# A change to a kernel

A Trainium2 kernel in raw Bass. Each change is traced through the code before it is run; then its result is given, and at the end why.

## The inputs

From the reference program:

~~~python
D_MODEL = 1024
BATCH = 1
SEQ = 512
DEPTH = 1
C_CONV = 512
CONV_WIDTH = 31
RW_HEADS = 8
RW_HEAD_DIM = 64
RW_WIDTH = RW_HEADS * RW_HEAD_DIM
LORA_W = 32
LORA_A = 32
LORA_G = 96
N_BRANCH = 2
PK_HEADS = 8
PK_DIM = 256
PK_HALF = PK_DIM // 2
N_KEYS = 128
N_EXPERTS = N_KEYS * N_KEYS
PK_TOPK = 16
EXPERT_BLOCK = 128
NORM_EPS = 1e-6
LN_EPS = 1e-5
GN_EPS = 64e-5
COL_CONV = 2 * C_CONV
COL_RKV = 3 * RW_WIDTH
COL_LORA = LORA_W + LORA_A + LORA_G
COL_GATE = N_BRANCH * D_MODEL
D_IN = COL_CONV + COL_RKV + COL_LORA + COL_GATE
kernel_name = 'hybrid_conv_rwkv7_peer_block'
_drawn_inputs = setup_inputs
def setup_inputs(seed: int = 0) -> dict:
    key = jax.random.key(seed)
    ks = jax.random.split(key, 40)
    f32 = jnp.float32
    L = DEPTH
    def nrm(k, shape, std):
        return jax.random.normal(k, shape, f32) * std
    def ones_noise(k, shape, base=1.0):
        return base + 0.05 * jax.random.normal(k, shape, f32)
    return {
        'x': jax.random.normal(ks[0], (BATCH, SEQ, D_MODEL), f32),
        'norm_mix_g': ones_noise(ks[1], (L, D_MODEL)),
        'w_in': nrm(ks[2], (L, D_MODEL, D_IN), D_MODEL ** -0.5),
        'conv_dw': nrm(ks[3], (L, CONV_WIDTH, C_CONV), CONV_WIDTH ** -0.5),
        'conv_dw_b': nrm(ks[4], (L, C_CONV), 0.02),
        'conv_ln_g': ones_noise(ks[5], (L, C_CONV)),
        'conv_ln_b': nrm(ks[6], (L, C_CONV), 0.02),
        'conv_pw': nrm(ks[7], (L, C_CONV, D_MODEL), C_CONV ** -0.5),
        'conv_pw_b': nrm(ks[8], (L, D_MODEL), 0.02),
        'rw_mu': jax.random.uniform(ks[9], (L, COL_RKV + COL_LORA), f32),
        'rw_w0': jax.random.uniform(ks[10], (L, RW_WIDTH), f32, -5.0, -1.0),
        'rw_w2': nrm(ks[11], (L, LORA_W, RW_WIDTH), 0.3 * LORA_W ** -0.5),
        'rw_a0': nrm(ks[12], (L, RW_WIDTH), 0.1),
        'rw_a2': nrm(ks[13], (L, LORA_A, RW_WIDTH), LORA_A ** -0.5),
        'rw_g2': nrm(ks[14], (L, LORA_G, RW_WIDTH), LORA_G ** -0.5),
        'rw_k_k': ones_noise(ks[15], (L, RW_WIDTH), 0.85),
        'rw_k_a': ones_noise(ks[16], (L, RW_WIDTH)),
        'rw_r_k': nrm(ks[17], (L, RW_HEADS, RW_HEAD_DIM), 0.1),
        'rw_gn_g': ones_noise(ks[18], (L, RW_WIDTH)),
        'rw_gn_b': nrm(ks[19], (L, RW_WIDTH), 0.02),
        'rw_w_o': nrm(ks[20], (L, RW_WIDTH, D_MODEL), RW_WIDTH ** -0.5),
        'w_out': nrm(ks[21], (L, D_MODEL, D_MODEL), D_MODEL ** -0.5),
        'norm_ffn_g': ones_noise(ks[22], (L, D_MODEL)),
        'peer_wq': nrm(ks[23], (L, D_MODEL, PK_HEADS * PK_DIM), D_MODEL ** -0.5),
        'peer_keys': nrm(ks[24], (L, PK_HEADS, 2, N_KEYS, PK_HALF), PK_HALF ** -0.5),
        'peer_u': nrm(ks[25], (L, N_EXPERTS, D_MODEL), D_MODEL ** -0.5),
        'peer_v': nrm(ks[26], (L, N_EXPERTS, D_MODEL), 0.25),
        'norm_f_g': ones_noise(ks[27], (D_MODEL,)),
    }
def setup_inputs(seed=0):
    import zlib
    import numpy as np
    out = dict(_drawn_inputs(seed))
    spreads = {}
    factors = {'conv_dw_b': 3.136,
     'conv_ln_b': 4.842,
     'conv_pw_b': 3.677,
     'rw_w2': 5.589,
     'rw_a0': 3.529,
     'rw_k_k': 12.095,
     'rw_gn_g': 3.119,
     'rw_gn_b': 15.329,
     'conv_ln_g': 3.101,
     'norm_ffn_g': 3.207}
    for name, (base, spread) in spreads.items():
        noise = np.random.default_rng([zlib.crc32(name.encode()), seed]).standard_normal(out[name].shape)
        drawn = base * np.exp(spread * noise) if base else spread * noise
        out[name] = __import__('jax').numpy.asarray(drawn.astype(out[name].dtype))
    for name, factor in factors.items():
        out[name] = (out[name] * factor).astype(out[name].dtype)
    return out
~~~

## The kernel

This version passes the check below. Parts that the changes do not touch are left out, as marked.

~~~python
from contextlib import ExitStack
import numpy as np
import concourse.bass as bass
from concourse import mybir
F32 = mybir.dt.float32
F32R = mybir.dt.float32r
U32 = mybir.dt.uint32
ALU = mybir.AluOpType
ACT = mybir.ActivationFunctionType
AX = mybir.AxisListType
P = 128
D, T = 1024, 512
DC = D // P
CB = 512 // P
TAPS = 31
HEADS, HD = 8, 64
CHUNK = 64
TT = T // P
# ... lines 19 to 27 stand in the diff
VOFF = {}
_o = 0
for _n, _c in VEC:
    VOFF[_n] = _o
    _o += _c
NVEC = _o
W_RKV, W_CONV, W_MIX, W_OUT, W_Q = 0, 12, 20, 44, 52
NW = 68
WRAW, WSPL = 4, 2
MIX_ORDER = [("a", 0), ("b", 0), ("a", 1), ("b", 1)]
for _d in range(DC):
    MIX_ORDER += [("p", _d)] + ([("a", _d + 2), ("b", _d + 2)] if _d + 2 < DC else [])
G = 4
# ... lines 41 to 46 left out
def build(nc, xT, consts, reset, vecs, wlora, wall, w2a2, g2, keysT, uT, v_tab, w_dram, g_dram, yT):
    def at(name, kb, shape, dt=F32):
        return nc.alloc_sbuf_tensor_at(name, shape, dt, offset=16512 + int(kb * KB))
    cst = at("cst", 0, [P, NCONST, P])
# ... lines 51 to 80 left out
    kh = at("kh", 101, [P, 2, CB, P])
    rt = at("rt", 105, [P, 2, CB, P])
    be = at("be", 109, [P, 2, CB, P])
    ke = at("ke", 113, [P, 2, CB, P])
    ld = at("ld", 117, [P, CB, P])
    ep = at("ep", 119, [P, CB, P])
    em = at("em", 121, [P, CB, P])
    ex = at("ex", 123, [P, CB, P])
    aa = at("aa", 125, [P, CB, P])
    kn = at("kn", 127, [P, CB, P])
    k2 = at("k2", 129, [P, CB, P])
    bb = at("bb", 131, [P, CB, P])
    sqh = at("sqh", 133, [P, CB, P])
# ... lines 94 to 106 stand in the diff
    state = at("state", 203, [P, CB, P])
    sdec = at("sdec", 205, [P, CB, P])
    yt = r_in
    bonus = k_in
    cyH = at("cyH", 125, [P, CB, T], F32R)
    cyL = at("cyL", 133, [P, CB, T], F32R)
    oH = at("oH", 157, [P, CB, T], F32R)
    oL = at("oL", 165, [P, CB, T], F32R)
    mixH = at("mixH", 173, [P, DC, T], F32R)
    mixL = at("mixL", 44, [P, DC, T], F32R)
    sga = at("sga", 60, [P, 2, T])
    sgw = at("sgw", 64, [P, 2, T])
    ma = at("ma", 68, [P, T])
# ... lines 120 to 149 left out
    uH = at("uH", 28, [P, 2, DC, P], F32R)
    uL = at("uL", 36, [P, 2, DC, P], F32R)
    vraw = at("vraw", 44, [P, 2, G, 512])
    vH = at("vH", 60, [P, 4, 512], F32R)
    vL = at("vL", 68, [P, 4, 512], F32R)
    ge = at("ge", 84, [P, 2, T])
    af = at("af", 157, [P, 2, T])
    gl = at("gl", 161, [P, 2, PRE, T])
    wg = at("wg", 169, [P, 2, NTB, G, T_W])
    aH = at("aH", 125, [P, 2 * G, T], F32R)
    aL = at("aL", 141, [P, 2 * G, T], F32R)
    yo = at("yo", 12, [P, 2, T])
    sq3 = at("sq3", 16, [P, 2, T])
# ... lines 163 to 168 stand in the diff
    def bc1(a, n):
        return a.unsqueeze(2).broadcast_to([P, a.shape[1], n, a.shape[2]])
    def bc2(a, n):
        return a.unsqueeze(3).broadcast_to([P, a.shape[1], a.shape[2], n])
    def bc(col, n):
        return col.unsqueeze(2).broadcast_to([P, col.shape[1], n])
    with ExitStack() as ctx:
        def sem(name):
            return ctx.enter_context(nc.semaphore(name))
        bank = [ctx.enter_context(nc.psum_tensor(f"bank{i}", [P, 512], F32)) for i in range(8)]
        filled = [sem(f"bank{i}_filled") for i in range(8)]
        taken = [sem(f"bank{i}_taken") for i in range(8)]
        turn = {}
# ... lines 182 to 219 left out
        def wait_filled(eng, name):
            eng.wait_ge(filled[turn[name][0]], turn[name][1])
        def wait_taken(eng, name):
            eng.wait_ge(taken[turn[name][0]], turn[name][2])
        def fill_sem(name):
            return filled[turn[name][0]]
        def take_sem(name):
            return taken[turn[name][0]]
        def ps(name):
            return bank[turn[name][0]]
        @block.tensor
        def _(pe):
            def begin(name, b):
                if takes[b]:
                    pe.wait_ge(taken[b], takes[b])
                fills[b] += 1
                takes[b] += 1
                turn[name] = (b, fills[b], takes[b])
                return bank[b]
            def mm(out, lhsT, rhs, start=True, stop=True):
                return pe.matmul(out, lhsT, rhs, start=start, stop=stop, skip_group_check=True)
            def mm3(out, lH, lL, rH, rL, first, last):
                mm(out, lH, rH, first, False)
                mm(out, lH, rL, False, False)
                return mm(out, lL, rH, False, last)
            def project(name, b, n, xH, xL):
                o = begin(name, b)
# ... lines 247 to 250 left out
                last.then_inc(fill_sem(name), 1)
            def mean_square(name, b, sqt, nth):
                o = begin(name, b)
                fills[b] -= 1
                for c in range(DC):
                    pe.wait_ge(sq_ready, nth * DC + c + 1)
                    mm(o[:, :], C(C_M1024), sqt[:, c % 2, :], c == 0, c == DC - 1).then_inc(sq_used, 1)
# ... lines 258 to 261 left out
            for name, b, lo, n in (("lora_a", 1, 0, LW + LA), ("lora_b", 2, LW + LA, LG)):
                o = begin(name, b)
# ... lines 264 to 266 left out
                last.then_inc(fill_sem(name), 1)
            for n in range(W_MIX):
                project(f"w{n}", (3, 1)[n % 2], n, hH, hL)
            def conv_stats():
                o = begin("cmean", 2)
                for i in range(CB):
                    pe.wait_ge(conv_out, i + 1)
                    last = mm(o[:, :], C(C_M512), cy[:, i, :], i == 0, i == CB - 1)
# ... lines 275 to 278 left out
                o = begin("cvar", 2)
                for i in range(CB):
                    pe.wait_ge(cy_sq, i + 1)
                    last = mm(o[:, :], C(C_M512), glu[:, i, 0:T], i == 0, i == CB - 1)
# ... lines 283 to 286 left out
            def tile_bank():
                ring[0] += 1
                return ring[0] % 5
            def low_rank(t):
                ts_ = slice(t * P, (t + 1) * P)
                for name, r0, r1 in (("zw", 0, LW), ("za", LW, LW + LA)):
                    o = begin(f"{name}{t}", tile_bank())
                    for i in range(CB):
                        last = mm(o[:, i * P:(i + 1) * P], w2a2_s[r0:r1, i * P:(i + 1) * P], lwa[r0:r1, ts_])
                    last.then_inc(fill_sem(f"{name}{t}"), 1)
            def head_sum(name, s, t):
                o = begin(f"{name}{t}", tile_bank())
                pe.wait_ge(s, t + 1)
                mm(o[:, :], C(C_HEAD1), sqh[:, :, :].rearrange("p a b -> p (a b)")).then_inc(
                    fill_sem(f"{name}{t}"), 1)
            def token_major(t):
                pe.wait_ge(feats_ready, t + 1)
                for name, src in (("nkt", nkt[:, t % 2]), ("v", v_in[:, :, t * P:(t + 1) * P]),
                                  ("be", be[:, t % 2]), ("ke", ke[:, t % 2])):
                    o = begin(f"{name}T{t}", tile_bank())
# ... lines 307 to 312 stand in the diff
                for name, l, r in (("M", "n", "b"), ("MT", "b", "n"), ("ak", "k", "n"), ("rb", "b", "r"),
                                   ("rq", "k", "r")):
                    for par in range(2):
# ... lines 316 to 322 stand in the diff
                    for par in range(2):
# ... lines 324 to 362 stand in the diff
                o = begin(f"SA{c}", 5)
                wait_taken(pe, f"MV{t}")
                wait_taken(pe, f"W1{t}")
# ... lines 366 to 372 stand in the diff
                else:
                    pe.wait_ge(state_ready, 1)
                for i in range(CB):
                    last = mm(o[rows, i * P:(i + 1) * P], w1t[:, t % 2, i, rows], state[:, i, :], False, i == CB - 1)
                last.then_inc(fill_sem(f"SA{c}"), 1)
                st = begin(f"ST{c}", 6)
                wait_taken(pe, f"keT{t}")
                for i in range(CB):
                    q = slice(i * P, (i + 1) * P)
                    mm(st[:, q], ke_tok[rows, t % 2, q], v_tok[rows, t % 2, q], i == 0, False)
                y = begin(f"Y{c}", 7)
                for i in range(CB):
                    mm(y[:, i * CHUNK:(i + 1) * CHUNK], state[:, i, :], rt[:, t % 2, i, rows], i == 0, False)
                wait_taken(pe, f"beT{t}")
                wait_taken(pe, f"SA{c}")
                for i in range(CB):
                    q = slice(i * P, (i + 1) * P)
                    last = mm(st[:, q], be_tok[rows, t % 2, q], sa[rows, q], False, i == CB - 1)
                last.then_inc(fill_sem(f"ST{c}"), 1)
                for par in range(2):
                    wait_taken(pe, f"rb{par}_{t}")
                    wait_taken(pe, f"rq{par}_{t}")
# ... lines 395 to 402 stand in the diff
            head_sum("rk", rk_ready, 0)
            token_major(0)
            for t in range(TT):
                more = t + 1 < TT
                products(t)
                invert(t)
                if more:
                    low_rank(t + 1)
                solved(t)
                if more:
                    head_sum("kn", sqk_ready, t + 1)
                chunk(2 * t)
                if more:
# ... lines 416 to 419 left out
            def mix_block(k):
# ... lines 421 to 426 left out
                for name, b, c0, xH, xL in ((f"pw{d}", 5, 0, cyH, cyL), (f"wo{d}", 6, CB, oH, oL)):
                    o = begin(name, b)
# ... lines 429 to 431 left out
                    last.then_inc(fill_sem(name), 1)
            conv_stats()
            wait_taken(pe, f"Y{2 * TT - 1}")
            for i in range(CB):
                o = begin(f"gmean{i}", 0)
                mm(o[:, :], C(C_HEADM), yt[:, i, :]).then_inc(filled[0], 1)
                if i in (1, 3):
                    mix_block(2 + i // 2)
                o = begin(f"gvar{i}", 1)
                pe.wait_ge(ysq_ready, i + 1)
                mm(o[:, :], C(C_HEADM), gsq[:, :]).then_inc(filled[1], 1)
                o = begin(f"gate{i}", 2)
                mm(o[:, :], g2_s[:, i * P:(i + 1) * P], lgs[:, :]).then_inc(filled[2], 1)
# ... lines 445 to 454 left out
            def key_scores(m):
                o = begin(f"sc{m}", 1 + m % 2)
                wait_taken(pe, f"q{m}")
                for t in range(TT):
                    last = mm(o[:, t * P:(t + 1) * P], qt[:, m % 2, t * P:(t + 1) * P], keys[:, m, :])
                last.then_inc(fill_sem(f"sc{m}"), 1)
# ... lines 461 to 480 left out
            for t in range(TT):
                for j, (name, src) in enumerate((("e1", ee[:, t, 0, :]), ("e2", ee[:, t, 1, :]),
                                                 ("gt", best[:, t].rearrange("p a b -> p (a b)")))):
                    o = begin(f"{name}T{t}", j)
                    pe.transpose(o[:, 0:P], src, C(C_ID)).then_inc(fill_sem(f"{name}T{t}"), 1)
# ... lines 486 to 488 left out
            with pe.Fori(0, NPRE // 8) as i:
                for j in range(4):
                    for b in range(4):
# ... lines 492 to 496 left out
                        for k in range(4):
                            last = mm(o[:, k * P:(k + 1) * P], oh2[:, b, k, :], rh[:, b, k, :])
# ... lines 499 to 529 left out
        def _(sp):
            sp.dma_start(xin[:, :, :], xT).then_inc(s_x, 16)
            sp.dma_start(cst[:, :, :], consts).then_inc(s_cst, 16)
# ... lines 533 to 558 left out
            def store_g(n, s):
                sp.wait_ge(gelu_ready, n + 3)
                dst = g_dram[n] if isinstance(n, int) else g_dram[bass.ds(n, 1)].rearrange("n p t -> p (n t)")
                sp.dma_start(dst, ge[:, s, :]).then_inc(g_stored[s], 16)
# ... lines 563 to 613 left out
        def _(act):
            def fn(out, in_, f, **kw):
                return act.activation(out, in_, f, **kw)
            def root(out, name, k):
                return fn(out, ps(name)[:, :], ACT.Sqrt, bias=vc("eps", k))
# ... lines 619 to 625 left out
            def split_h(n):
# ... lines 627 to 631 left out
                fn(wH[:, n % WSPL, :, :], wraw[:, n % WRAW, :, :], ACT.Copy).then_inc(wh_ready, 1)
            act.wait_ge(s_x, 16)
            for c in range(DC):
                if c >= 2:
                    act.wait_ge(sq_used, c - 1)
                fn(sq[:, c % 2, :], xin[:, c, :], ACT.Square).then_inc(sq_ready, 1)
            act.wait_ge(sq_used, DC)
            act.wait_ge(s_cst, 48)
            root(rs[:, :], "ms1", 0).then_inc(take_sem("ms1"), 1)
            act.wait_ge(s_lora, 16)
            fn(wloH[:, :, :], wlo[:, :, :], ACT.Copy).then_inc(wloh_ready, 1)
# ... lines 643 to 646 left out
            for name, n in (("lora_a", LW + LA), ("lora_b", LG)):
                wait_filled(act, name)
                fn(shift[0:n, slot, 1:], ps(name)[0:n, :], ACT.Copy).then_inc(take_sem(name), 1)
                slot += 1
            act.wait_ge(lora_shifted, 1)
            fn(lwa[0:LW, :], sgb[0:LW, :], ACT.Tanh).then_inc(lora_ready, 1)
            act.wait_ge(lora_shifted, 2)
            fn(lgs[:, :], sgb[0:LG, :], ACT.Sigmoid).then_inc(lora_ready, 1)
            for n in range(12):
# ... lines 656 to 660 left out
                fn(shift[:, n % 2, 1:], ps(f"w{n}")[:, :], ACT.Copy).then_inc(take_sem(f"w{n}"), 1)
                split_h(n + 2)
            for i in range(CB):
# ... lines 664 to 667 left out
                fn(sgb[:, :], ps(f"w{n}")[:, :], ACT.Sigmoid).then_inc(take_sem(f"w{n}"), 1)
# ... lines 669 to 671 left out
            def conv_squares():
                for i in range(CB):
# ... lines 674 to 677 left out
                    fn(glu[:, i, 0:T], cy[:, i, :], ACT.Square).then_inc(cy_sq, 1)
            def decay_and_a(t):
                for name, dst, col in (("zw", ld, "w0"), ("za", aa, "a0")):
# ... lines 681 to 683 left out
                    for i in range(CB):
                        last = fn(dst[:, i, :], ps(f"{name}{t}")[:, i * P:(i + 1) * P], ACT.Sigmoid,
                                  bias=vc(col, i))
                    last.then_inc(take_sem(f"{name}{t}"), 1)
            def kk_squares(t):
# ... lines 689 to 691 left out
                fn(sqh[:, :, :], kn[:, :, :], ACT.Square).then_inc(sqk_ready, 1)
            def root_and_exps(t):
                wait_taken(act, f"kn{t}")
                fn(be[:, t % 2], be[:, t % 2], ACT.Sqrt).then_inc(kn_root, 1)
                act.wait_ge(cum_ready, t + 1)
                fn(em[:, :, :], bb[:, :, :], ACT.Exp, scale=-1.0)
                fn(ep[:, :, :], bb[:, :, :], ACT.Exp)
                fn(ex[:, :, :], ex[:, :, :], ACT.Exp).then_inc(exps_ready, 1)
            def token_copies(t):
                for name, dst in (("nkt", nkt_tok), ("v", v_tok), ("be", be_tok), ("ke", ke_tok)):
                    wait_filled(act, f"{name}T{t}")
                    if t >= 2:
                        wait_filled(act, f"Y{2 * t - 3}")
                    fn(dst[:, t % 2, :], ps(f"{name}T{t}")[:, :], ACT.Copy).then_inc(take_sem(f"{name}T{t}"), 1)
            def chunk_copies(c):
                rows = slice(CHUNK * (c % 2), CHUNK * (c % 2) + CHUNK)
                wait_filled(act, f"SA{c}")
                if c:
                    wait_filled(act, f"Y{c - 1}")
                fn(sa[rows, :], ps(f"SA{c}")[rows, :], ACT.Copy).then_inc(take_sem(f"SA{c}"), 1)
                wait_filled(act, f"Y{c}")
                fn(yt[:, :, c * CHUNK:(c + 1) * CHUNK],
                   ps(f"Y{c}")[:, 0:CB * CHUNK].rearrange("p (a b) -> p a b", b=CHUNK), ACT.Copy).then_inc(
                       take_sem(f"Y{c}"), 1)
            decay_and_a(0)
            kk_squares(0)
            root_and_exps(0)
            token_copies(0)
            for t in range(TT):
                more = t + 1 < TT
                if more:
                    decay_and_a(t + 1)
                wait_filled(act, f"W1{t}")
                if t >= 2:
                    wait_filled(act, f"Y{2 * t - 3}")
                fn(w1t[:, t % 2, :, :], ps(f"W1{t}")[:, :].rearrange("p (a b) -> p a b", b=P), ACT.Copy).then_inc(
                    take_sem(f"W1{t}"), 1)
                wait_filled(act, f"MV{t}")
                fn(mv[:, t % 2, :], ps(f"MV{t}")[:, :], ACT.Copy).then_inc(take_sem(f"MV{t}"), 1)
                if more:
                    kk_squares(t + 1)
                chunk_copies(2 * t)
                if more:
                    root_and_exps(t + 1)
                chunk_copies(2 * t + 1)
                if more:
                    token_copies(t + 1)
            split_h(W_MIX)
            split_h(W_MIX + 1)
            for c in range(DC):
                fn(hH[:, c, :], h[:, c, :], ACT.Copy).then_inc(h_again, 1)
            conv_squares()
            def gate(k):
# ... lines 745 to 749 left out
                fn((sga if kind == "a" else sgw)[:, d % 2, :], ps(name)[:, :], ACT.Sigmoid).then_inc(
                    take_sem(name), 1)
# ... lines 752 to 755 left out
            root(rs[:, :], "cvar", 1).then_inc(take_sem("cvar"), 1)
            for i in range(CB):
                wait_taken(act, f"gmean{i}")
                fn(gsq[:, :], yt[:, i, :], ACT.Square).then_inc(ysq_ready, 1)
# ... lines 760 to 764 left out
                root(ma[:, :], f"gvar{i}", 2).then_inc(take_sem(f"gvar{i}"), 1)
            for i in range(CB):
                act.wait_ge(cy_norm, CB - 1 + i + 1)
                fn(glu[:, i, 0:T], cy[:, i, :], ACT.Sigmoid).then_inc(cy_sig, 1)
# ... lines 769 to 777 left out
            for c in range(DC):
# ... lines 779 to 781 left out
                fn(sq2[:, c % 2, :], x1[:, c, :], ACT.Square).then_inc(sq_ready, 1)
            act.wait_ge(sq_used, 2 * DC)
            root(rs2[:, :], "ms2", 0).then_inc(take_sem("ms2"), 1)
            for m in range(2 * PKH):
# ... lines 786 to 788 left out
                fn(qt[:, m % 2, :], ps(f"q{m}")[:, :], ACT.Copy).then_inc(take_sem(f"q{m}"), 1)
                split_h(W_Q + m + 2)
            def u_high(n, lap, slot):
# ... lines 792 to 794 left out
                fn(uH[:, slot % 2, :, :], uraw[:, slot, :, :], ACT.Copy).then_inc(uh_ready, 1)
            def gelu(n, s):
                act.wait_ge(scores_done, n + 1)
                fn(ge[:, s, :], bank[4 + s][:, :], ACT.Gelu).then_inc(gelu_ready, 1)
# ... lines 799 to 815 left out
            fn(best[:, :, :, :], best[:, :, :, :], ACT.Exp).then_inc(best_exp, 1)
            for t in range(TT):
                for j, name in enumerate(("e1", "e2", "gt")):
                    wait_filled(act, f"{name}T{t}")
                    fn(et[:, j, t * P:(t + 1) * P], ps(f"{name}T{t}")[:, 0:P], ACT.Copy).then_inc(
                        take_sem(f"{name}T{t}"), 1)
            act.sem_inc(wst_ready, 2)
            def w_batches(i, j):
                for b in range(4):
                    act.wait_ge(wmm_done, 4 + 16 * i + 4 * j + b + 1)
                    o = 4 * (4 * (j % 2) + b)
                    fn(wst[:, j // 2, :, o:o + 4].rearrange("p e t -> p t e"),
                       bank[6 + b % 2][:, :].rearrange("p (t e) -> p t e", t=4), ACT.Copy).then_inc(wst_ready, 1)
# ... lines 829 to 840 left out
            def a_high(q, par, g):
                act.wait_ge(act_ready, G * q + g + 1)
                fn(aH[:, par * G + g, :], af[:, g % 2, :], ACT.Copy).then_inc(ah_ready, 1)
            def v_high(q, u):
# ... lines 845 to 851 left out
                fn(vH[:, u % 4, :], vraw[:, u // G, u % G, :], ACT.Copy).then_inc(vh_ready, 1)
# ... lines 853 to 885 left out
            for c in range(DC):
# ... lines 887 to 889 left out
                fn(sq3[:, c % 2, :], x1[:, c, :], ACT.Square).then_inc(sq_ready, 1)
            act.wait_ge(sq_used, 3 * DC)
            root(rs3[:, :], "ms3", 0).then_inc(take_sem("ms3"), 1)
        @block.vector
        def _(dve):
            count = [0]
            def tick(ins):
                count[0] += 1
                ins.then_inc(dve_order, 1)
# ... lines 899 to 910 left out
            tick(tsc(omka[:, :], vc("ka", 0, CB), -1.0, 1.0, ALU.mult, ALU.add))
# ... lines 912 to 928 left out
            stt(sgb[0:64, :], sdiff[0:64, :], vc("mua", 0, 1, 64), shift[0:64, 0, 1:], ALU.mult, ALU.add).then_inc(
# ... lines 930 to 936 left out
            stt(sgb[0:LG, :], sdiff[0:LG, :], vc("mub", 0, 1, LG), shift[0:LG, 1, 1:], ALU.mult, ALU.add).then_inc(
                lora_shifted, 1)
            for n in range(12):
                dst = (r_in, k_in, v_in)[n // 4]
# ... lines 941 to 943 left out
                stt(dst[:, n % 4, :], sdiff[:, :], vc("mu", n), shift[:, n % 2, 1:], ALU.mult, ALU.add).then_inc(
# ... lines 945 to 948 left out
            for i in range(CB):
# ... lines 950 to 952 left out
                tt(glu[:, i, TAPS - 1:], ps(f"w{n + 1}")[:, :], sgb[:, :], ALU.mult).then_inc(take_sem(f"w{n + 1}"), 1)
# ... lines 954 to 958 left out
            def taps(k):
                for _ in range(k):
                    if done_taps[0] == CB * TAPS:
                        return
                    i, j = divmod(done_taps[0], TAPS)
                    done_taps[0] += 1
                    if j == 0:
                        ins = tsc(cy[:, i, :], glu[:, i, 0:T], vc("dw", i * TAPS), vc("dwb", i), ALU.mult, ALU.add)
                    else:
                        dve.wait_ge(dve_order, last_tap[0])
                        ins = stt(cy[:, i, :], glu[:, i, j:j + T], vc("dw", i * TAPS + j), cy[:, i, :],
                                  ALU.mult, ALU.add)
                    if j < TAPS - 1:
                        tick(ins)
                        last_tap[0] = count[0]
                    else:
                        ins.then_inc(conv_out, 1)
# ... lines 976 to 985 stand in the diff
                tick(tsc(flat(ld[:, :, :]), flat(ld[:, :, :]), -float(np.exp(-0.5)), None, ALU.mult))
                after()
                if t >= 2:
                    wait_filled(dve, f"Y{2 * t - 3}")
                tick(dve.tensor_tensor_scan(flat(bb[:, :, :]), rst[:, :], flat(ld[:, :, :]), 0.0, ALU.mult, ALU.add))
                after()
                tt(flat(ex[:, :, :]), flat(bb[:, :, :]), flat(ld[:, :, :]), ALU.subtract).then_inc(cum_ready, 1)
                tt(kn[:, :, :], k_in[:, :, tsl], bc(vc("kk", 0, CB), P), ALU.mult).then_inc(kn_ready, 1)
                wait_taken(dve, f"za{t}")
                for i in range(CB):
                    ins = tsc(k2[:, i, :], aa[:, i, :], vc("ka", i), omka[:, i:i + 1], ALU.mult, ALU.add)
                tick(ins)
                after()
                tick(tt(k2[:, :, :], k_in[:, :, tsl], k2[:, :, :], ALU.mult))
                wait_filled(dve, f"kn{t}")
                tsc(flat(be[:, s]), ps(f"kn{t}")[:, :], 1e-24, None, ALU.max).then_inc(take_sem(f"kn{t}"), 1)
                after()
            def keys_and_rates(t):
                tsl, s = slice(t * P, (t + 1) * P), t % 2
# ... lines 1005 to 1017 left out
            def scaled(t):
                tsl, s = slice(t * P, (t + 1) * P), t % 2
                tick(tt(kh[:, s], k2[:, :, :], em[:, :, :], ALU.mult))
                tick(dve.tensor_copy(pend[:, s], ep[:, :, CHUNK - 1::CHUNK]))
                after()
                tick(tt(bh[:, s], bb[:, :, :], em[:, :, :], ALU.mult))
                wait_filled(dve, f"rk{t}")
                tt(bonus[:, :, tsl], ps(f"rk{t}")[:, :].rearrange("p (a b) -> p a b", b=P), v_in[:, :, tsl],
                   ALU.mult).then_inc(take_sem(f"rk{t}"), 1)
                after()
                for src, dst in ((bh, be), (kh, ke)):
                    for i in range(CB):
                        pe_ = pend[:, s, i, :].unsqueeze(2).broadcast_to([P, 2, CHUNK])
                        ins = tt(dst[:, s, i, :].rearrange("p (c n) -> p c n", n=CHUNK),
                                 src[:, s, i, :].rearrange("p (c n) -> p c n", n=CHUNK), pe_, ALU.mult)
# ... lines 1033 to 1064 stand in the diff
                            if name not in turn:
# ... lines 1066 to 1072 stand in the diff
                s = (c // 2) % 2
                if c:
                    wait_taken(dve, f"ST{c - 1}")
                else:
                    dve.wait_ge(state_ready, 1)
                tick(tt(sdec[:, :, :], state[:, :, :], bc(pend[:, s, :, c % 2], P), ALU.mult))
                after()
                wait_filled(dve, f"ST{c}")
                wait_filled(dve, f"SA{c}")
                wait_filled(dve, f"Y{c}")
                for par in range(2):
                    rows = slice(HD * par, HD * par + HD)
                    ins = tt(state[rows, :, rows],
                             ps(f"ST{c}")[rows, :].rearrange("p (a b) -> p a b", b=P)[:, :, rows],
                             sdec[rows, :, rows], ALU.add)
                ins.then_inc(take_sem(f"ST{c}"), 1)
# ... lines 1089 to 1109 left out
            for i in range(CB):
                tt(cy[:, i, :], cy[:, i, :], ps("cmean")[:, :], ALU.subtract).then_inc(
                    cy_norm if i < CB - 1 else take_sem("cmean"), 1)
# ... lines 1113 to 1118 left out
            for i in range(CB):
                tick(tt(cy[:, i, :], cy[:, i, :], rs[:, :], ALU.mult))
                after()
                tsc(cy[:, i, :], cy[:, i, :], vc("lng", i), vc("lnb", i), ALU.mult, ALU.add).then_inc(cy_norm, 1)
            for i in range(CB):
                wait_filled(dve, f"gmean{i}")
                tt(yt[:, i, :], yt[:, i, :], ps(f"gmean{i}")[:, :], ALU.subtract).then_inc(take_sem(f"gmean{i}"), 1)
# ... lines 1126 to 1132 left out
                tick(tsc(yt[:, i, :], yt[:, i, :], vc("gng", i), vc("gnb", i), ALU.mult, ALU.add))
                after()
                tick(tt(yt[:, i, :], yt[:, i, :], bonus[:, i, :], ALU.add))
                after()
                wait_filled(dve, f"gate{i}")
                tt(yt[:, i, :], yt[:, i, :], ps(f"gate{i}")[:, :], ALU.mult).then_inc(take_sem(f"gate{i}"), 1)
# ... lines 1139 to 1150 left out
            for k in range(4, len(MIX_ORDER)):
# ... lines 1152 to 1157 left out
                stt(ma[:, :], ps(f"pw{d}")[:, :], vc("pwb", d), sga[:, d % 2, :], ALU.add, ALU.mult).then_inc(
                    take_sem(f"pw{d}"), 1)
                wait_taken(dve, f"gb{d}")
                wait_filled(dve, f"wo{d}")
                tt(mb[:, :], ps(f"wo{d}")[:, :], sgw[:, d % 2, :], ALU.mult).then_inc(take_sem(f"wo{d}"), 1)
                wait_taken(dve, f"pw{d}")
                wait_taken(dve, f"wo{d}")
                tick(tt(mm_[:, :], ma[:, :], mb[:, :], ALU.add))
# ... lines 1166 to 1171 left out
            for d in range(DC):
                dve.wait_ge(xr_loaded, 16)
                wait_filled(dve, f"wout{d}")
                tt(x1[:, d, :], ps(f"wout{d}")[:, :], x1[:, d, :], ALU.add).then_inc(take_sem(f"wout{d}"), 1)
# ... lines 1176 to 1185 left out
            for m in range(2 * PKH):
# ... lines 1187 to 1189 left out
                S = [ps(f"sc{m}")[:, t * P:(t + 1) * P] for t in range(TT)]
# ... lines 1191 to 1200 left out
                ins.then_inc(take_sem(f"sc{m}"), 1)
# ... lines 1202 to 1208 left out
            iota16 = C(C_IOTA)[:, 0:TOPK]
            for t in range(TT):
                tick(tt(cand[:, :, :, :], bc2(tv[:, t, 0], TOPK), bc1(tv[:, t, 1], TOPK), ALU.add))
# ... lines 1212 to 1230 left out
                for j in range(2):
                    tick(tt(oneh[:, :, :], bc(cf[:, j, :], TOPK),
                            iota16.unsqueeze(1).broadcast_to([P, PKH * TOPK, TOPK]), ALU.is_equal))
# ... lines 1234 to 1237 left out
                    tick(dve.tensor_reduce(ee[:, t, j, :], oneh[:, :, :], AX.X, ALU.add))
                    after()
            hk = "p a b c -> p (a b) c"
            rows = best[:, :, :, :].rearrange(hk)
# ... lines 1242 to 1244 left out
            tt(rows, rows, bc(flat_sum, TOPK), ALU.subtract).then_inc(best_sub, 1)
            dve.wait_ge(best_exp, 1)
            tick(dve.tensor_reduce(flat_sum, rows, AX.X, ALU.add))
# ... lines 1248 to 1250 left out
            tt(rows, rows, bc(flat_sum, TOPK), ALU.mult).then_inc(ee_ready, 1)
# ... lines 1252 to 1259 left out
            with dve.Fori(0, NPRE // 8) as i:
                for j in range(4):
                    for b in range(4):
                        dve.wait_ge(wmm_done, 16 * i + 4 * j + b + 1)
                        for k in range(4):
                            tok = bass.ds(2 * T_W * i + 16 * j + 4 * b + k, 1)
                            ins = tsc(rh[:, b, k, :], C(C_IOTA), et[:, 0, tok], et[:, 2, tok],
                                      ALU.is_equal, ALU.mult)
                        tsc(oh2[:, b, 3, :], C(C_IOTA), et[:, 1, tok], None, ALU.is_equal).then_inc(rh_ready, 1)
# ... lines 1269 to 1286 left out
            def add_up(q, sweep):
                for j in range(4):
                    dve.wait_ge(sweep_done, 8 * q + 4 * sweep + j + 1)
                    dst = x1[:, 4 * sweep + j, :]
                    tt(dst, bank[j][:, :], dst, ALU.add).then_inc(acc_added, 1)
# ... lines 1292 to 1340 left out
        def _(pool):
# ... lines 1342 to 1355 left out
            with pool.Fori(0, NPRE // 8) as i:
                pool.tensor_copy(e2s[:, :], et[:, 1, bass.ds(2 * T_W * i, 2 * T_W)]).then_inc(pool_order, 1)
                pool.wait_ge(pool_order, i + 1)
                for j in range(4):
                    for b in range(4):
                        pool.wait_ge(wmm_done, 16 * i + 4 * j + b + 1)
                        pool.sem_inc(batch_begun, 1)
                        for k in range(3):
                            tok = 16 * j + 4 * b + k
                            ins = pool.tensor_scalar(oh2[:, b, k, :], C(C_IOTA), e2s[:, tok:tok + 1], None,
                                                     ALU.is_equal)
                        ins.then_inc(oh2_ready, 1)
                pool.wait_ge(oh2_ready, 16 * i + 16)
def constants():
    i, j = np.arange(P)[:, None], np.arange(P)[None, :]
    c = np.zeros((NCONST, P, P), np.float32)
    c[C_ID] = i == j
# ... lines 1373 to 1384 stand in the diff
    return np.asarray(v).reshape(-1, P).T
def kernel(x, norm_mix_g, w_in, conv_dw, conv_dw_b, conv_ln_g, conv_ln_b, conv_pw, conv_pw_b,
           rw_mu, rw_w0, rw_w2, rw_a0, rw_a2, rw_g2, rw_k_k, rw_k_a, rw_r_k, rw_gn_g, rw_gn_b,
           rw_w_o, w_out, norm_ffn_g, peer_wq, peer_keys, peer_u, peer_v, norm_f_g):
    import concourse.bacc as bacc
    from concourse.bass_utils import run_bass_kernel_spmd
    def pad(v):
        return np.pad(np.asarray(v), (0, P - len(v)))[:, None]
    def blocks(w):
        w = np.asarray(w)
        return w.reshape(w.shape[0] // P, P, w.shape[1] // P, P).transpose(2, 1, 0, 3)
    w = np.asarray(w_in)[0]
    r0 = 2 * 512
# ... lines 1398 to 1404 left out
    for kind, d in MIX_ORDER:
        order += [(ga if kind == "a" else gb)[d][None] if kind != "p" else np.concatenate([pw[d], wo[d]], 1)[None]]
    order += [blocks(w_out[0]), blocks(peer_wq[0])]
    mu = np.asarray(rw_mu)[0]
    dw = np.asarray(conv_dw)[0].reshape(TAPS, CB, P).transpose(2, 1, 0).reshape(P, CB * TAPS)
    cols = {"gmix": columns(norm_mix_g[0]), "dw": dw, "dwb": columns(conv_dw_b[0]), "lng": columns(conv_ln_g[0]),
            "lnb": columns(conv_ln_b[0]), "pwb": columns(conv_pw_b[0]), "mu": columns(mu[:1536]),
            "mua": pad(mu[1536:1600]), "mub": pad(mu[1600:1696]), "w0": columns(rw_w0[0]), "a0": columns(rw_a0[0]),
            "kk": columns(rw_k_k[0]), "ka": columns(rw_k_a[0]), "rk": columns(np.asarray(rw_r_k)[0].reshape(-1)),
            "gng": columns(rw_gn_g[0]), "gnb": columns(rw_gn_b[0]), "gffn": columns(norm_ffn_g[0]),
            "gf": columns(norm_f_g), "eps": np.full((P, 3), (NORM_EPS, LN_EPS, GN_EPS), np.float32)}
    consts, reset = constants()
    arrays = {
        "xT": np.asarray(x)[0].T.reshape(DC, P, T).transpose(1, 0, 2),
        "consts": consts,
        "reset": reset,
        "vecs": np.concatenate([cols[n] for n, _ in VEC], 1),
        "wlora": w[:, lo0:ga0].reshape(DC, P, LW + LA + LG).transpose(1, 0, 2),
        "wall": np.concatenate(order, 0),
        "w2a2": np.concatenate([np.asarray(rw_w2)[0], np.asarray(rw_a2)[0]], 0),
        "g2": np.asarray(rw_g2)[0],
        "keysT": np.asarray(peer_keys)[0].reshape(2 * PKH, NK, P).transpose(2, 0, 1),
        "uT": np.asarray(peer_u)[0].reshape(NK, NK, DC, P).transpose(0, 3, 2, 1),
        "v_tab": np.asarray(peer_v)[0],
# ... lines 1429 to 1431 left out
    for name, a in arrays.items():
        arrays[name] = a = np.ascontiguousarray(a)
        args[name] = nc.dram_tensor(name, a.shape, mybir.dt.from_np(a.dtype), kind="ExternalInput").ap()
    args["w_dram"] = nc.dram_tensor("w_dram", (NTB, P, NK, T_W), F32, kind="Internal").ap()
    args["g_dram"] = nc.dram_tensor("g_dram", (NPRE, P, T), F32, kind="Internal").ap()
# ... lines 1437 to 1440 left out
~~~

## The check

Each version is built for the chip and then run in the instruction-level simulator with its race detector on. The run must end, and the outputs must be finite and agree with the reference within bounds. A version can fail by a data race, a semaphore race, a deadlock, NaN or inf, wrong values, a read of memory that it has not written, or a refusal by the build. The simulator fills memory that was never written with NaN and refuses most reads of bytes that still belong to an earlier tile.

## Change 1, to the kernel above

~~~diff
--- before.py
+++ after.py
@@ -19,9 +19,9 @@
 LW, LA, LG = 32, 32, 96
 PKH, TOPK, NK = 8, 16, 128
 NORM_EPS, LN_EPS, GN_EPS = 1e-6, 1e-5, 64e-5
-C_ID, C_M1024, C_M512, C_HEAD1, C_HEADM, C_STRICT, C_INCL, C_E1, C_E1T, C_E2, C_E4, C_E8, C_E16, C_E32, \
-    C_IOTA = range(15)
-NCONST = 15
+C_ID, C_M1024, C_M512, C_HEAD1, C_HEADM, C_IOTA = range(6)
+K_ID, K_STRICT, K_INCL, K_E1, K_E1T, K_E2, K_E4, K_E8, K_E16, K_E32 = range(10)
+NCONST = 6 + 5
 VEC = [("gmix", DC), ("dw", CB * TAPS), ("dwb", CB), ("lng", CB), ("lnb", CB), ("pwb", DC), ("mu", 12),
        ("mua", 1), ("mub", 1), ("w0", CB), ("a0", CB), ("kk", CB), ("ka", CB), ("rk", CB), ("gng", CB),
        ("gnb", CB), ("gffn", DC), ("gf", DC), ("eps", 3)]
@@ -94,13 +94,13 @@
     pend = at("pend", 202, [P, 2, CB, 2])
     tok = [at(n, 135 + 4 * i, [P, 2, CB * P]) for i, n in enumerate(["v_tok", "be_tok", "ke_tok", "nkt_tok"])]
     v_tok, be_tok, ke_tok, nkt_tok = tok
-    lt = at("lt", 151, [P, 2, 4, P])
-    nn = at("nn", 155, [P, 2, 4, P])
-    xx = at("xx", 159, [P, 2, 4, P])
-    mak = at("mak", 163, [P, 2, 4, P])
-    nt = at("nt", 167, [P, 2, 2, 4, P])
-    mrb = at("mrb", 175, [P, 2, 2, 4, P])
-    mrk = at("mrk", 183, [P, 2, 2, 4, P])
+    lt = at("lt", 151, [P, 2, CB, CHUNK])
+    nn = at("nn", 153, [P, 2, CB, CHUNK])
+    xx = at("xx", 155, [P, 2, CB, CHUNK])
+    mak = at("mak", 157, [P, 2, CB, CHUNK])
+    nt = at("nt", 159, [P, 2, 2, CB, CHUNK])
+    mrb = at("mrb", 163, [P, 2, 2, CB, CHUNK])
+    mrk = at("mrk", 167, [P, 2, 2, CB, CHUNK])
     w1t = at("w1t", 191, [P, 2, CB, P])
     mv = at("mv", 195, [P, 2, 512])
     sa = at("sa", 199, [P, 512])
@@ -163,6 +163,9 @@
     rs3 = at("rs3", 20, [P, T])
     def C(i):
         return cst[:, i, :]
+    def K(i):
+        m = cst[:, 6 + i // 2, CHUNK * (i % 2):CHUNK * (i % 2 + 1)]
+        return m.unsqueeze(1).broadcast_to([P, CB, CHUNK])
     def vc(name, i=0, n=1, rows=P):
         o = VOFF[name] + i
         return vec[0:rows, o:o + n]
@@ -307,6 +310,12 @@
                     for i in range(CB):
                         last = pe.transpose(o[:, i * P:(i + 1) * P], src[:, i, :], C(C_ID))
                     last.then_inc(fill_sem(f"{name}T{t}"), 1)
+            CHUNKS = (slice(0, CHUNK), slice(CHUNK, P))
+            def blocks_product(o, par, left, right):
+                for i in range(CB):
+                    for c in CHUNKS:
+                        last = mm(o[c, i * CHUNK:(i + 1) * CHUNK], left[c, par, i, :], right[c, par, i, :])
+                return last
             def products(t):
                 pe.wait_ge(feats_ready, t + 1)
                 f = {"n": nkt, "b": bh, "k": kh, "r": rt}
@@ -316,7 +325,9 @@
                         rows = slice(HD * par, HD * par + HD)
                         o = begin(f"{name}{par}_{t}", tile_bank())
                         for i in range(CB):
-                            last = mm(o[:, i * P:(i + 1) * P], f[l][rows, t % 2, i, :], f[r][rows, t % 2, i, :])
+                            for c in CHUNKS:
+                                last = mm(o[c, i * CHUNK:(i + 1) * CHUNK], f[l][rows, t % 2, i, c],
+                                          f[r][rows, t % 2, i, c])
                         last.then_inc(fill_sem(f"{name}{par}_{t}"), 1)
             def invert(t):
                 for lv in range(5):
@@ -324,39 +335,35 @@
                         o = begin(f"X{lv}{par}_{t}", tile_bank())
                         wait_taken(pe, f"MT{par}_{t}")
                         wait_taken(pe, f"M{par}_{t}" if lv == 0 else f"N{lv - 1}{par}_{t}")
-                        for i in range(4):
-                            last = mm(o[:, i * P:(i + 1) * P], lt[:, par, i, :], nn[:, par, i, :])
-                        last.then_inc(fill_sem(f"X{lv}{par}_{t}"), 1)
+                        blocks_product(o, par, lt, nn).then_inc(fill_sem(f"X{lv}{par}_{t}"), 1)
                     for par in range(2):
                         wait_taken(pe, f"X{lv}{par}_{t}")
                         if lv:
                             wait_taken(pe, f"NT{lv - 1}{par}_{t}")
                         if lv < 4:
                             o = begin(f"N{lv}{par}_{t}", tile_bank())
-                            for i in range(4):
-                                last = mm(o[:, i * P:(i + 1) * P], nt[:, t % 2, par, i, :], xx[:, par, i, :])
-                            last.then_inc(fill_sem(f"N{lv}{par}_{t}"), 1)
+                            blocks_product(o, par, nt[:, t % 2], xx).then_inc(fill_sem(f"N{lv}{par}_{t}"), 1)
                         o = begin(f"NT{lv}{par}_{t}", tile_bank())
-                        for i in range(4):
-                            last = mm(o[:, i * P:(i + 1) * P], xx[:, par, i, :], nt[:, t % 2, par, i, :])
-                        last.then_inc(fill_sem(f"NT{lv}{par}_{t}"), 1)
+                        blocks_product(o, par, xx, nt[:, t % 2]).then_inc(fill_sem(f"NT{lv}{par}_{t}"), 1)
             def solved(t):
                 o = begin(f"W1{t}", tile_bank())
                 wait_taken(pe, f"nktT{t}")
                 for par in range(2):
                     wait_taken(pe, f"NT4{par}_{t}")
                     for i in range(CB):
-                        c = (2 * i + par) * HD
-                        last = mm(o[HD * par:HD * par + HD, i * P:(i + 1) * P], nkt_tok[:, t % 2, c:c + HD],
-                                  nt[:, t % 2, par, i, :])
+                        q = slice((2 * i + par) * HD, (2 * i + par + 1) * HD)
+                        for c in CHUNKS:
+                            last = mm(o[HD * par:HD * par + HD, i * P + c.start:i * P + c.stop],
+                                      nkt_tok[c, t % 2, q], nt[c, t % 2, par, i, :])
                 last.then_inc(fill_sem(f"W1{t}"), 1)
                 o = begin(f"MV{t}", tile_bank())
                 wait_taken(pe, f"vT{t}")
                 for par in range(2):
                     wait_taken(pe, f"ak{par}_{t}")
                     for i in range(CB):
-                        c = (2 * i + par) * HD
-                        last = mm(o[:, c:c + HD], mak[:, par, i, :], v_tok[:, t % 2, c:c + HD])
+                        q = slice((2 * i + par) * HD, (2 * i + par + 1) * HD)
+                        for c in CHUNKS:
+                            last = mm(o[c, q], mak[c, par, i, :], v_tok[c, t % 2, q])
                 last.then_inc(fill_sem(f"MV{t}"), 1)
             def chunk(c):
                 t, rows = c // 2, slice(CHUNK * (c % 2), CHUNK * (c % 2) + CHUNK)
@@ -366,7 +373,7 @@
                 for par in range(2):
                     for i in range(CB):
                         q = (2 * i + par) * HD
-                        mm(o[rows, q:q + HD], nt[:, t % 2, par, i, rows], mv[:, t % 2, q:q + HD],
+                        mm(o[rows, q:q + HD], nt[rows, t % 2, par, i, :], mv[rows, t % 2, q:q + HD],
                            par == 0 and i == 0, False)
                 if c:
                     wait_taken(pe, f"ST{c - 1}")
@@ -395,8 +402,8 @@
                     for i in range(CB):
                         q = slice((2 * i + par) * HD, (2 * i + par + 1) * HD)
                         yo_ = y[HD * par:HD * par + HD, i * CHUNK:(i + 1) * CHUNK]
-                        mm(yo_, v_tok[rows, t % 2, q], mrk[rows, t % 2, par, i, rows], False, False)
-                        last = mm(yo_, sa[rows, q], mrb[rows, t % 2, par, i, rows], False, True)
+                        mm(yo_, v_tok[rows, t % 2, q], mrk[rows, t % 2, par, i, :], False, False)
+                        last = mm(yo_, sa[rows, q], mrb[rows, t % 2, par, i, :], False, True)
                 last.then_inc(fill_sem(f"Y{c}"), 1)
             low_rank(0)
             head_sum("kn", sqk_ready, 0)
@@ -976,10 +983,11 @@
             dve.memset(state[:, :, :], 0.0).then_inc(state_ready, 1)
             def flat(a):
                 return a.rearrange("p a b -> p (a b)")
+            def heads(name):
+                return ps(name)[:, 0:CB * CHUNK].rearrange("p (a b) -> p a b", b=CHUNK)
             def masked(name, dst, mask, par):
                 wait_filled(dve, name)
-                m = C(mask).unsqueeze(1).broadcast_to([P, 4, P])
-                tt(dst, ps(name)[:, :].rearrange("p (a b) -> p a b", b=P), m, ALU.mult).then_inc(take_sem(name), 1)
+                tt(dst, heads(name), K(mask), ALU.mult).then_inc(take_sem(name), 1)
             def decays(t):
                 tsl, s = slice(t * P, (t + 1) * P), t % 2
                 wait_taken(dve, f"zw{t}")
@@ -1033,32 +1041,29 @@
                 ins.then_inc(feats_ready, 1)
             def masks_and_inverse(t):
                 s = t % 2
-                ident4 = C(C_ID).unsqueeze(1).broadcast_to([P, 4, P])
                 for par in range(2):
                     name = f"M{par}_{t}"
                     wait_filled(dve, name)
-                    tick(tt(xx[:, par], ps(name)[:, :].rearrange("p (a b) -> p a b", b=P),
-                            C(C_E1).unsqueeze(1).broadcast_to([P, 4, P]), ALU.mult))
+                    tick(tt(xx[:, par], heads(name), K(K_E1), ALU.mult))
                     after()
-                    tt(nn[:, par], xx[:, par], ident4, ALU.add).then_inc(take_sem(name), 1)
+                    tt(nn[:, par], xx[:, par], K(K_ID), ALU.add).then_inc(take_sem(name), 1)
                     taps(1)
                 for par in range(2):
                     name = f"MT{par}_{t}"
                     wait_filled(dve, name)
-                    tick(tt(lt[:, par], ps(name)[:, :].rearrange("p (a b) -> p a b", b=P),
-                            C(C_STRICT).unsqueeze(1).broadcast_to([P, 4, P]), ALU.mult))
+                    tick(tt(lt[:, par], heads(name), K(K_STRICT), ALU.mult))
                     after()
-                    tick(tt(nt[:, s, par], lt[:, par], C(C_E1T).unsqueeze(1).broadcast_to([P, 4, P]), ALU.mult))
+                    tick(tt(nt[:, s, par], lt[:, par], K(K_E1T), ALU.mult))
                     after()
-                    tt(nt[:, s, par], nt[:, s, par], ident4, ALU.add).then_inc(take_sem(name), 1)
+                    tt(nt[:, s, par], nt[:, s, par], K(K_ID), ALU.add).then_inc(take_sem(name), 1)
                     taps(1)
-                for name, dst, mask in (("ak", mak, C_STRICT), ("rb", mrb, C_INCL), ("rq", mrk, C_INCL)):
+                for name, dst, mask in (("ak", mak, K_STRICT), ("rb", mrb, K_INCL), ("rq", mrk, K_INCL)):
                     for par in range(2):
                         masked(f"{name}{par}_{t}", dst[:, par] if dst is mak else dst[:, s, par], mask, par)
                         taps(1)
                 for lv in range(5):
                     for par in range(2):
-                        masked(f"X{lv}{par}_{t}", xx[:, par], (C_E2, C_E4, C_E8, C_E16, C_E32)[lv], par)
+                        masked(f"X{lv}{par}_{t}", xx[:, par], (K_E2, K_E4, K_E8, K_E16, K_E32)[lv], par)
                         taps(1)
                     for par in range(2):
                         for name, dst in ((f"N{lv}{par}_{t}", nn[:, par]), (f"NT{lv}{par}_{t}", nt[:, s, par])):
@@ -1066,7 +1071,7 @@
                                 continue
                             wait_filled(dve, name)
                             wait_filled(dve, f"NT{lv}{par}_{t}")
-                            tt(dst, ps(name)[:, :].rearrange("p (a b) -> p a b", b=P), dst, ALU.add).then_inc(
+                            tt(dst, heads(name), dst, ALU.add).then_inc(
                                 take_sem(name), 1)
                         taps(1)
             def new_state(c):
@@ -1373,12 +1378,14 @@
     c[C_M1024], c[C_M512] = 1.0 / D, 1.0 / 512
     c[C_HEAD1] = i // HD == j // HD
     c[C_HEADM] = c[C_HEAD1] / HD
-    same = i // CHUNK == j // CHUNK
-    c[C_STRICT], c[C_INCL] = same & (i < j), same & (i <= j)
-    for k, b in ((C_E1, 1), (C_E2, 2), (C_E4, 4), (C_E8, 8), (C_E16, 16), (C_E32, 32)):
-        c[k] = (i // (2 * b) == j // (2 * b)) & (i % (2 * b) >= b) & (j % (2 * b) < b)
-    c[C_E1T] = c[C_E1].T
     c[C_IOTA] = j + 0 * i
+    i, j = np.arange(P)[:, None] % CHUNK, np.arange(CHUNK)[None, :]
+    masks = {K_ID: i == j, K_STRICT: i < j, K_INCL: i <= j}
+    for k, b in ((K_E1, 1), (K_E2, 2), (K_E4, 4), (K_E8, 8), (K_E16, 16), (K_E32, 32)):
+        masks[k] = (i // (2 * b) == j // (2 * b)) & (i % (2 * b) >= b) & (j % (2 * b) < b)
+    masks[K_E1T] = (i // 2 == j // 2) & (j % 2 == 1) & (i % 2 == 0)
+    for k, m in masks.items():
+        c[6 + k // 2, :, CHUNK * (k % 2):CHUNK * (k % 2 + 1)] = m
     reset = np.broadcast_to((np.arange(T) % CHUNK != 0).astype(np.float32), (P, T))
     return np.ascontiguousarray(c.transpose(1, 0, 2)), np.ascontiguousarray(reset)
 def columns(v):
~~~

### Trace

1. The hunks in order.
- Constants: `NCONST` 15 → 11; masks `K_*` packed two to a slot of `cst`.
- `lt`, `nn`, `xx`, `mak`, `nt`, `mrb`, `mrk` shrink from 128 to 64 columns and move.
- New `K(i)`, a broadcast view of `cst`.
- New `CHUNKS`, `blocks_product` on TensorE.
- `products`: two matmuls per `i`, output partitions `c`, columns 0..255.
- `invert`: X, N, NT through `blocks_product`.
- `solved`: W1 and MV split by chunk, contraction over 64 partitions.
- `chunk`: SA contracts over `rows` only; Y reads all 64 columns of `mrk`, `mrb`.
- VectorE: `heads`, `masked`, `masks_and_inverse` read columns 0..255.
- `constants()` builds the packed masks.
No semaphore, wait or increment count changes.

2. Constants. `K(i)` reads slot `6 + i // 2`, half `i % 2`; `K_E32` = 9 gives slot 10, columns 64..127, inside 11 slots. The host writes with the same expression. Rows use `i % CHUNK`, so both partition halves hold the same local mask; the largest block, `2 * b` = 64, equals the chunk, so the old masks were block diagonal with identical blocks. Old `C_E1.T` at [i, j] needs j odd, i even, same pair, which is the new `K_E1T`. `C_IOTA` is assigned before `i, j` are rebound. The masks agree.

3. SBUF offsets. `[P, 2, CB, CHUNK]` fp32 is 2·4·64·4 = 2048 bytes: `lt` 151–153, `nn` 153–155, `xx` 155–157, `mak` 157–159. The five-dimensional ones are 4096 bytes: `nt` 159–163, `mrb` 163–167, `mrk` 167–171. They are disjoint and lie inside the old range 151–191. `oH` (157) and `oL` (165) already overlapped that range; the lines that write them are left out.

4. `products`. Operands `f[l][rows, t % 2, i, c]` start at partition 0 for `par` = 0 and 64 for `par` = 1. Each `par` calls `begin` with its own `tile_bank()`, and consecutive ring values differ modulo 5. Inside one bank all eight matmuls use the same `rows`; only `o[c, ...]` alternates between partitions 0..63 and 64..127. The Trainium skill, "PSUM — Partial Sum Buffer", states that different column tiles may access one bank at once on disjoint partitions, while different row tiles may not, and software has to synchronise them. Here there is one row tile per bank, which closes the point. Every matmul has `start=True`, so each overwrites, and a later start clears only bits. Columns 0..255 are written on 128 partitions, exactly what `heads` reads.

5. `blocks_product`, for `X00_0`. The Trainium skill, "TensorE: Matmul & The Clock Gate", states that the row position comes from the start partition of `lhsT` and `rhs`, the column position from that of the output. i = 0, c = 0:64 is tile (0, 0) writing partitions 0..63, columns 0..63; c = 64:128 is tile (64, 64) writing partitions 64..127 of the same columns. This alternates through i = 3, columns 192..255. Two row tiles now write one bank with no wait between them, but in quadrants 0–1 against 2–3. The measured collision is per bank and quadrant, so this case is doubtful under a by-bank rule and clean under a by-quadrant rule. The values equal the diagonal blocks of the old product.

6. `solved`, W1. Does a bank and quadrant receive writes from two row tiles?
`mm(o[HD * par:HD * par + HD, i * P + c.start:i * P + c.stop], nkt_tok[c, t % 2, q], nt[c, t % 2, par, i, :])`
- par 0, i 0, c = 0:64: operands on partitions 0..63, output partitions 0..63, columns 0..63.
- par 0, i 0, c = 64:128: operands on partitions 64..127, output partitions 0..63, columns 64..127.
- par 0, i 2: columns 256..319, then 320..383, same partitions.
- par 1, i 3: output partitions 64..127, columns 384..447 from row 0, 448..511 from row 64.
The output partitions depend on `par`, the operand partitions on `c`. Consecutive matmuls are therefore tiles (0, 0) and (64, 0), both 64 by 64, both into quadrants 0–1 of the one bank from `begin(f"W1{t}", tile_bank())`.

7. What orders those two writes? The waits are the one on `taken` in `begin` and `wait_taken(pe, f"nktT{t}")` before the loops, and `wait_taken(pe, f"NT4{par}_{t}")` once per `par`; none stands inside the `c` loop, and only `last` increments a semaphore. Matmuls start and finish in program order, but row tiles run concurrently, starting a few nanoseconds apart. The Trainium skill, "PSUM — Partial Sum Buffer", records that two TensorE writes from different row tiles of one tiling mode into one bank and quadrant raise the collision error at four or more fp32 columns; these write 64 each. Disjoint columns do not help. The old code contracted over all 128 partitions with `nkt_tok[:, ...]`, so it had no row tiles here. This is a new PSUM bank conflict, present in the instruction stream at `solved(0)` on every schedule.

8. MV. `mm(o[c, q], mak[c, par, i, :], v_tok[c, t % 2, q])` gives tiles (0, 0) and (64, 64), the diagonal case of step 5. `q` runs 0..63 up to 448..511 over both `par`, so the copy of the whole bank reads written bytes. The last W1 matmul and the first MV matmul go to different banks.

9. `chunk`. SA: `nt[rows, ...]` and `mv[rows, ...]` match in partitions; start is set on the first matmul only, and the other seven find their bits clear and overwrite. The following `w1t[:, t % 2, i, rows]` matmuls contract over 128 partitions and accumulate into bank 5. A 64-row matmul now directly precedes a 128-row one there, with only a wait on `ST{c - 1}` or `state_ready` between, neither of which concerns the earlier matmul. The Trainium skill does not say how a change of tile size is ordered, so this stays a lesser doubt. Y: `mrk[rows, ..., :]` is the old diagonal block, one row tile per chunk.

10. VectorE. `tt(xx[:, par], heads(name), K(K_E1), ...)` has one PSUM input, shapes [P, 4, 64] throughout. `nn`, `lt`, `nt`, `mak`, `mrb`, `mrk` are written on all 128 partitions before their `take_sem` increment, and TensorE waits on those as before; `wait_taken(pe, f"X{lv}{par}_{t}")` covers its read of `xx`. `tick` and `after()` between dependent instructions remain.

11. Weighing. Masks, offsets, values and semaphore counts hold. The certain fault is W1: row tiles 0 and 64 write the same bank and quadrants back to back with nothing between them. If the check works by whole bank, `blocks_product` in `invert(0)` is met earlier with the same kind of fault. The builder could refuse such a pair instead, but the printed lines show no such check. The forecast is a PSUM bank conflict between unordered TensorE writes, at the latest in `solved(0)`.

Verdict before the run: it fails with a data race (chance of passing: 24 in 100).

### Result

The version failed with a data race.

~~~text
PsumBankConflict: PSUM bank conflict (core 0): PE WRITE(bank4) and the earlier PE WRITE(bank4) both use PSUM bank 4, partitions 0-31, and nothing orders them: the earlier instruction is PE instruction #875 and engine PE is only synchronized with PE instructions through #858. PSUM collision: two Tensor Engine matmuls from different row tiles (stationary operands at SBUF partitions 0 and 64, tiling mode 64x64) write the same PSUM bank quadrant (partitions 0-63 and 0-63) without ordering. The PE array runs different row tiles of one tiling mode concurrently; on trn2 this is NRT error 1004 (PSUM_COLLISION) at 4 or more fp32 columns per matmul and silently wrong sums at 1-2 columns.
Prior Instruction I-1184 :  PE Matmult wait:S[bank0_taken]>=10 out=[dt.float32@bank4_set:[[512, 64], [1, 64]]] in=[dt.float32@nt_102_set:[[1024, 64], [1, 64]], dt.float32@nkt_tok_97_set:[[1024, 64], [1, 64]]] start_tensor_calc=True stop_tensor_calc=True tile_size=(64, 64) tile_position=(0, 0) 
Current Instruction I-1185 :  PE Matmult out=[dt.float32@bank4_set+64:[[512, 64], [1, 64]]] in=[dt.float32@nt_102_set+65536:[[1024, 64], [1, 64]], dt.float32@nkt_tok_97_set+65536:[[1024, 64], [1, 64]]] start_tensor_calc=True stop_tensor_calc=True tile_size=(64, 64) tile_position=(64, 0) 
~~~

## Trying a fix

Steps 6 and 7 found this fault. Instructions #875 and the next are `par` = 0, `i` = 0 of `solved`: tiles (0, 0) and (64, 0), columns 0 and 64 of bank 4, partitions 0-63. Each row tile needs its own bank; `blocks_product` and MV never mix row tiles within a quadrant.

~~~diff
--- before.py
+++ after.py
@@ -347,14 +347,14 @@
                         blocks_product(o, par, xx, nt[:, t % 2]).then_inc(fill_sem(f"NT{lv}{par}_{t}"), 1)
             def solved(t):
-                o = begin(f"W1{t}", tile_bank())
                 wait_taken(pe, f"nktT{t}")
-                for par in range(2):
-                    wait_taken(pe, f"NT4{par}_{t}")
-                    for i in range(CB):
-                        q = slice((2 * i + par) * HD, (2 * i + par + 1) * HD)
-                        for c in CHUNKS:
+                for name, c in zip((f"W0{t}", f"W1{t}"), CHUNKS):
+                    o = begin(name, tile_bank())
+                    for par in range(2):
+                        wait_taken(pe, f"NT4{par}_{t}")
+                        for i in range(CB):
+                            q = slice((2 * i + par) * HD, (2 * i + par + 1) * HD)
                             last = mm(o[HD * par:HD * par + HD, i * P + c.start:i * P + c.stop],
                                       nkt_tok[c, t % 2, q], nt[c, t % 2, par, i, :])
-                last.then_inc(fill_sem(f"W1{t}"), 1)
+                    last.then_inc(fill_sem(name), 1)
                 o = begin(f"MV{t}", tile_bank())
                 wait_taken(pe, f"vT{t}")
@@ -370,4 +370,5 @@
                 o = begin(f"SA{c}", 5)
                 wait_taken(pe, f"MV{t}")
+                wait_taken(pe, f"W0{t}")
                 wait_taken(pe, f"W1{t}")
                 for par in range(2):
@@ -732,6 +733,8 @@
                 if t >= 2:
                     wait_filled(act, f"Y{2 * t - 3}")
-                fn(w1t[:, t % 2, :, :], ps(f"W1{t}")[:, :].rearrange("p (a b) -> p a b", b=P), ACT.Copy).then_inc(
-                    take_sem(f"W1{t}"), 1)
+                for name, q in ((f"W0{t}", slice(0, CHUNK)), (f"W1{t}", slice(CHUNK, P))):
+                    wait_filled(act, name)
+                    fn(w1t[:, t % 2, :, q], ps(name)[:, :].rearrange("p (a b) -> p a b", b=P)[:, :, q],
+                       ACT.Copy).then_inc(take_sem(name), 1)
                 wait_filled(act, f"MV{t}")
                 fn(mv[:, t % 2, :], ps(f"MV{t}")[:, :], ACT.Copy).then_inc(take_sem(f"MV{t}"), 1)
~~~

Each W1 bank now receives one row tile, and ScalarE copies from each bank only the 64 columns per `i` written there. The extra `begin` shifts the five-bank ring by one per `t`, but the tenants it newly waits for, such as NT41 and zw, are already taken before those points. The remaining risks are the 64-row to 128-row sequence of SA in bank 5 and left-out lines that name a ring bank directly; both look small. Chance of passing: 84 in 100.

The patched version passed the check.

The run confirms that separate banks for the two row tiles of W1 remove the conflict, and no second fault shows; it was not run on a chip. The patch cures the fault and gives up one more ring bank per `t`. The forecast's sentence about the ring is false in one point. The `begin` of kn does newly wait for zw: zw is five turns before kn, in the same bank. But `head_sum("kn", sqk_ready, t + 1)` now waits for it in `begin`, and it need not be taken by then. ScalarE takes zw in `decay_and_a(t + 1)`, before the `kk_squares(t + 1)` that this matmul awaits anyway, so the new wait closes no cycle.

## Why change 1 failed

The rule stands in the message and in the Trainium skill, "PSUM — Partial Sum Buffer", which agree: different row tiles of one tiling mode must not write one bank quadrant unordered, even at disjoint columns. The old code contracted over all 128 partitions of `nkt_tok`, so W1 had no row tiles.

A chip would be harmed: the skill records error 1004 at four or more fp32 columns, and these matmuls write 64 (not run on a chip).

The trace in hindsight. Steps 6 and 7 decided it, and they hold. One detail was false: step 1 says that all seven tensors move, but `lt` stays at 151, as step 3 lists it; this did not bear on the verdict.

The diagonal tiles (0, 0) and (64, 64) of steps 5 and 8 are accepted by the checker: `invert(0)` precedes W1 without a report, and the patched version keeps `blocks_product` and MV. It also keeps the 64-row then 128-row matmuls into bank 5 from step 9. Both doubts are settled for the simulator only. Step 3 left the writers of `oH` and `oL` open as left-out lines, and step 11 set aside a builder refusal, which did not occur.

To carry over. When a 128-partition contraction is split into 64-partition matmuls, list for each matmul the operand start partition, the output partitions and the bank, and compare all of them, not only neighbours. Different operand starts in one tiling mode writing the same bank and quadrant need separate banks or quadrants, or an ordering between them, even at disjoint columns.
